# A change to a kernel

A Trainium2 kernel in raw Bass. Each change is traced through the code before it is run; then its result is given, and at the end why.

## The inputs

From the reference program:

~~~python
D_MODEL = 1024
BATCH = 1
SEQ = 256
DEPTH = 2
BLOCK = 128
EPS = 1e-6
NEG = -1e30
MLA_HEADS = 8
MLA_Q_RANK = 256
MLA_KV_RANK = 128
MLA_NOPE = 64
MLA_ROPE = 32
MLA_V = 64
MLA_WIDTH = MLA_HEADS * MLA_V
ROPE_THETA = 10000.0
SWA_HEADS = 8
SWA_KV_HEADS = 2
SWA_GROUP = SWA_HEADS // SWA_KV_HEADS
SWA_HEAD_DIM = 64
SWA_WINDOW = 128
SWA_WIDTH = SWA_HEADS * SWA_HEAD_DIM
SWA_KV_WIDTH = SWA_KV_HEADS * SWA_HEAD_DIM
DIFF_HEADS = 4
DIFF_HEAD_DIM = 64
DIFF_WIDTH = DIFF_HEADS * 2 * DIFF_HEAD_DIM
REL_BUCKETS = 32
REL_MAX_DIST = 128
REL_HEADS = SWA_HEADS + DIFF_HEADS
N_BRANCH = 3
IN_SPLITS = (MLA_Q_RANK, MLA_KV_RANK, MLA_ROPE, MLA_WIDTH,
             SWA_WIDTH, SWA_KV_WIDTH, SWA_KV_WIDTH, SWA_WIDTH,
             DIFF_WIDTH, DIFF_WIDTH, DIFF_WIDTH, DIFF_WIDTH,
             N_BRANCH * D_MODEL)
IN_COLS = sum(IN_SPLITS)
DEPTH_2 = 1
GRID_W = 64
CTX_LEN = 256
NA_HEAD_DIM = 64
N_NA_HEADS = (D_MODEL // 2) // NA_HEAD_DIM
NA_WIN_H = 8
NA_WIN_W = 16
def setup_inputs(seed=0):
    out = dict(first_inputs(seed))
    for name, value in second_inputs(seed + 1).items():
        if name != "x":
            out[name + "_2"] = value
    return out
def setup_inputs(seed=0):
    import zlib
    import numpy as np
    out = dict(_drawn_inputs(seed))
    spreads = {}
    factors = {'g_q': 2.696, 'sink': 8.0, 'g_post2_2': 4.34, 'na_rpb_2': 7.704}
    for name, (base, spread) in spreads.items():
        noise = np.random.default_rng([zlib.crc32(name.encode()), seed]).standard_normal(out[name].shape)
        drawn = base * np.exp(spread * noise) if base else spread * noise
        out[name] = jnp.asarray(drawn.astype(out[name].dtype))
    for name, factor in factors.items():
        out[name] = (out[name] * factor).astype(out[name].dtype)
    return out
~~~

## The kernel

This version passes the check below. Parts that the changes do not touch are left out, as marked.

~~~python
from contextlib import ExitStack
import math
import numpy as np
import concourse.bass as bass
from concourse import mybir
ALU = mybir.AluOpType
ACT = mybir.ActivationFunctionType
F32 = mybir.dt.float32
U32 = mybir.dt.uint32
AX_X = mybir.AxisListType.X
P = 128
D = 1024
S = 256
KT = D // P
TT = S // P
LAYERS = 2
EPS = 1e-6
NEG = -1e30
SPLIT = dict(cq=256, ckv=128, kr=32, za=512, qb=512, kb=128, vb=128, zb=512, qc=512, kc=512, vc=512, zc=512, g=3 * D)
COL, _o = {}, 0
for _k, _n in SPLIT.items():
    COL[_k] = _o
    _o += _n
IN_COLS = _o
MLA_H, NOPE, ROPE, VD = 8, 64, 32, 64
QK = NOPE + ROPE
BAND = 3 * P
REL = 512
SLOT = 4 * 512
RING = 6
MRING = 12
def layer_loads():
    loads = []
    def chunk(name, rows, c0, w):
        for r in range(0, rows, 512):
            loads.append((name, r, min(4, (rows - r) // P), c0, w))
# ... lines 37 to 56 left out
LOADS = layer_loads()
NLOAD = len(LOADS)
# ... lines 59 to 99 left out
JOBS = layer_jobs()
NJOB = len(JOBS)
BANKS = 3
assert NJOB % BANKS == 0, NJOB
FIRST_FILL = next(n for n, j in enumerate(JOBS) if j[0] == "z")
FIRST_WO = next(n for n, j in enumerate(JOBS) if j[0] == "wo")
JOB_OF = {}
for _n, _j in enumerate(JOBS):
    JOB_OF[_j[0], _j[1]] = _n
LAST_USER = {}
# ... lines 110 to 112 left out
UNITS = [("swa", h, 0) for h in range(8)] + [("diff", h, c) for h in range(4) for c in range(2)] + [("mla", h, 0) for h in range(8)]
NU = len(UNITS)
TURN = {}
# ... lines 116 to 118 left out
NTURN = len(TURN)
TICKS = NU + 1
def fill_jobs(t):
    n = FIRST_WO - FIRST_FILL
    return range(FIRST_FILL + t * n // TICKS, FIRST_FILL + (t + 1) * n // TICKS)
def tile_of(u):
    kind, h, _ = UNITS[u]
    if kind == "swa":
        return h // 2, h % 2 == 1
    if kind == "diff":
        return 4 + h, True
    return 8 + h // 2, h % 2 == 1
def pv_after(tile):
    return 2 * (tile + 1) if tile < 4 else 8 + tile - 3 if tile < 8 else 12 + 2 * (tile - 7)
def turns_upto(u):
    return sum(1 for x in TURN if x <= u)
def rotation(n, half):
    r = np.zeros((n, n), np.float32)
    for b in range(0, n, 2 * half):
        for i in range(half):
            r[b + i, b + half + i] = -1.0
            r[b + half + i, b + i] = 1.0
    return r.T.copy()
def bucket(rel):
    n = np.abs(rel)
    nf = np.maximum(n, 1).astype(np.float32)
    large = 8 + (np.log(nf / np.float32(8)) / np.float32(math.log(16.0)) * np.float32(8)).astype(np.int32)
    return np.where(rel > 0, 16, 0) + np.where(n < 8, n, np.minimum(large, 15))
# ... lines 147 to 189 left out
CONST, NCONST = {}, []
# ... lines 191 to 196 left out
def t5_onehot():
    rel = np.arange(REL) - 255
    b = bucket(rel)
    out = np.zeros((33, REL), np.float32)
    out[b, np.arange(REL)] = 1.0
    out[32] = np.where(np.abs(rel) <= 128, 0.0, NEG)
    return out
def na_onehot():
    qc, kc = np.arange(64)[:, None], np.arange(64)[None, :]
    dc = np.clip(kc - qc + 15, 0, 30)
    w0 = np.clip(qc - 8, 0, 48)
    out = np.zeros((32, 64, 64), np.float32)
    inside = (kc >= w0) & (kc < w0 + 16)
    out[np.where(inside, dc, 0), qc, kc] = inside
    out[31] = np.where(inside, 0.0, NEG)
    return out.reshape(32, 4096)
# ... lines 213 to 216 left out
NLV = _o
# ... lines 218 to 221 left out
NVV = _o
class Signal:
    def __init__(self, sem, per=0, base=0):
        self.sem, self.per, self.base, self.l, self.n = sem, per, base, 0, 0
    def enter(self, l):
        self.l, self.n = l, 0
    def at(self, l, k):
        assert not isinstance(l, int) or l * self.per + k + self.base > 0, "a wait that has nothing to wait for"
        assert isinstance(l, int) or k + self.base > 0, "a wait that may be against zero"
        return l * self.per + k + self.base
    def up(self):
        self.n += 1
        return 1
    def last(self):
        return self.at(self.l, self.n)
NA_H, HG_H, CH = 8, 4, 32
NCHUNK = 2 * S // CH
IN2 = {k: 512 * i for i, k in enumerate(("qn", "kn", "vn", "qh", "zf", "zb", "ih", "gh"))}
def second_loads():
    loads = []
    for c in range(12):
        for r in (0, 512):
            loads.append(("w_mod_2", r, 4, 512 * c, 512))
    for c in IN2.values():
        for r in (0, 512):
            loads.append(("w_in_2", r, 4, c, 512))
    for c in range(2):
        for r in (0, 512):
            loads.append(("w_out_2", r, 4, 512 * c, 512))
    return loads
LOADS2 = second_loads()
# ... lines 253 to 282 left out
JOB2 = {(j[0], j[1]): n for n, j in enumerate(JOBS2)}
LAST2 = {i: n for n, j in enumerate(JOBS2) for i in j[2]}
# ... lines 285 to 287 left out
def fill2(t):
    n = AFTER_FILL2 - FILL2
    return range(FILL2 + t * n // TICKS2, FILL2 + (t + 1) * n // TICKS2)
def chunk_at(d, p):
    return p if d == 0 else (7 - p if p < 8 else 23 - p)
NE, CAP, FF = 16, 32, 2752
HALF = FF // 2
PIECE = [(0, 512), (512, 512), (1024, HALF - 1024)]
DT = -(-HALF // P)
GROUP = P // CAP
MLOAD = 24 + 12
def down_tiles(i):
    return [(j, min(P, HALF - j * P)) for j in (2 * i, 2 * i + 1) if j < DT]
def blocks_kernel(nc, A, out):
    scr_t5 = nc.dram_tensor("t5_rows", (12, P, REL), F32, kind="Internal").ap()
    scr_na = nc.dram_tensor("na_rows", (120, 4096), F32, kind="Internal").ap()
    with ExitStack() as ctx:
        arena = ctx.enter_context(nc.sbuf_tensor("arena", [P, 53200], F32))
        psum = ctx.enter_context(nc.psum_tensor("banks", [P, 8, 512], F32))
        def sem(name):
            return ctx.enter_context(nc.semaphore(name))
        mark = [0]
        def take(n, at=None):
            if at is None:
                at = mark[0]
                mark[0] += n
                assert mark[0] <= 53200, mark[0]
            return arena[:, at:at + n]
        ring = take(RING * SLOT).rearrange("p (s n) -> p s n", s=RING)
        q0 = mark[0]
        G = take(24 * S)
        hT = take(8 * S)
# ... lines 320 to 341 left out
        E = take(3 * 512)
# ... lines 343 to 348 left out
        def C(name):
            later, a, b = CONST[name]
            return (cst2 if later else cst)[:, a:b]
        def V(name, i=0, n=None):
            a, b = VV[name]
            return vv[:, a + i:(b if n is None else a + i + n)]
        def L(name, i=0, n=None):
            a, b = LV[name]
            return lv[:, a + i:(b if n is None else a + i + n)]
        def view(t, a, b):
            return t.rearrange("p (a b) -> p a b", a=a, b=b)
        ident, ones = C("ident"), C("ones")
        xv, xnv = view(x, 2, D), view(xn, 2, D)
        Gv, hTv, zv = view(G, 24, S), view(hT, 8, S), view(zs, 12, S)
        MR = G[:, 0:3 * D]
# ... lines 364 to 370 left out
        NAH = arena[:, q0 + 24 * S:q0 + 24 * S + 4096]
        EN = G[:, 0:4096]
        T5 = E[:, 0:REL]
        T5S = E[:, REL:2 * REL]
        TAB = th[:, 0:12 + 120]
        ss, ms, rs = small[:, 0:2], small[:, 2:4], small[:, 4:6]
        AB = small[:, 8:40]
# ... lines 378 to 388 left out
        SB = [psum[:, 3, :], psum[:, 4, :]]
        TB, OB, MB = psum[:, 5, :], psum[:, 6, :], psum[:, 7, :]
        OBv = view(OB, 2, S)
        ring_full = [sem(f"ring_full{i}") for i in range(RING)]
        job_done = Signal(sem("product_done"), NJOB)
# ... lines 394 to 429 left out
        def enter(name, l):
            for s_ in by_engine[name]:
                s_.enter(l)
        def leave(name):
            for s_ in by_engine[name]:
                if s_.per and s_ is not job_done:
                    assert s_.n == s_.per, (s_.sem.name if hasattr(s_.sem, "name") else s_, name, s_.n, s_.per)
        def made(l, j):
            return (l + 1) * NJOB + j + 1
        def reader(j):
            return bank_read[j % BANKS].sem
        def free(l, j):
            return bank_read[j % BANKS].at(l, j // BANKS)
        def taken(l, j):
            return bank_read[j % BANKS].at(l, j // BANKS + 1)
        def dram(name, l, r, k, c0, w):
            return A[name][bass.ds(l, 1), r:r + k * P, c0:c0 + w].rearrange("o (k p) c -> p (o k) c", p=P)
        block = ctx.enter_context(nc.Block())
        @block.sync
        def _(sp):
            sp.sem_inc(job_done.sem, NJOB)
            for s_ in (*bank_read, misc_read, x_done, pt_done):
                sp.sem_inc(s_.sem, s_.base)
            with sp.Fori(0, LAYERS) as l:
                for i, (name, r, k, c0, w) in enumerate(LOADS):
                    if i < RING:
                        sp.wait_ge(job_done.sem, l * NJOB + LAST_USER[i - RING + NLOAD] + 1)
                    else:
                        sp.wait_ge(job_done.sem, (l + 1) * NJOB + LAST_USER[i - RING] + 1)
                    s_ = i % RING
                    sp.dma_start(view(ring[:, s_, 0:k * w], k, w), dram(name, l, r, k, c0, w)).then_inc(ring_full[s_], 16)
# ... lines 461 to 475 left out
                def slot(i):
                    if i not in waited:
                        waited.add(i)
                        pe.wait_ge(ring_full[i % RING], 16 * (l * (NLOAD // RING) + i // RING + 1))
                    _, _, k, _, w = LOADS[i]
                    return view(ring[:, i % RING, 0:k * w], k, w)
                def pair(b, i0, c0, rhs, rows=P):
                    for i in range(2):
                        for kt in range(8):
                            w = slot(i0 + kt // 4)[:, kt % 4, c0 + i * P:c0 + i * P + P]
                            mm = pe.matmul(b[:, i * S:i * S + S], w, rhs[:, kt, :], start=kt == 0, stop=kt == 7)
                    return mm
                def one(outp, i0, cols, rhs):
                    for kt in range(8):
                        mm = pe.matmul(outp, cols(slot(i0 + kt // 4)[:, kt % 4, :]), rhs[:, kt, :], start=kt == 0, stop=kt == 7)
                    return mm
# ... lines 492 to 596 left out
                def turn(u):
                    n = TURN[u]
                    pe.wait_ge(pn_done.sem, pn_done.at(l, u + 1))
                    pe.wait_ge(pt_done.sem, pt_done.at(l, n))
                    for kt in range(2):
                        for t in range(2):
                            mm = pe.transpose(TB[:, kt * S + t * P:kt * S + t * P + P],
                                              Ev[:, u % 3, t * S + kt * P:t * S + kt * P + P], ident)
                    mm.then_inc(t_done.sem, t_done.up())
                def values(u):
                    kind, h, _ = UNITS[u]
                    n, (m, _) = TURN[u], tile_of(u)
                    pe.wait_ge(pt_done.sem, pt_done.at(l, n + 1))
                    if m >= 2:
                        pe.wait_ge(o_read.sem, o_read.at(l, m - 1))
                    rows = slice(0, P) if kind == "diff" else slice(64 * (h % 2), 64 * (h % 2) + 64)
                    for kt in range(2):
                        v_ = (vbv[:, kt, 64 * (h // 4):64 * (h // 4) + 64] if kind == "swa" else
                              vcv[:, kt, h * P:h * P + P] if kind == "diff" else vmv[:, kt, h * 64:h * 64 + 64])
                        mm = pe.matmul(OBv[rows, m % 2, :], v_, pTv[:, n % 2, kt * S:kt * S + S], start=kt == 0, stop=kt == 1)
                    mm.then_inc(pv_done.sem, pv_done.up())
# ... lines 618 to 698 left out
                def copy_job(j, outp, inp, func=ACT.Copy, **kw):
                    act.wait_ge(job_done.sem, made(l, j))
                    nc.scalar.activation(outp, inp, func, **kw).then_inc(reader(j), 1)
# ... lines 702 to 744 left out
                def softmax_exp(u):
                    kind, h, c = UNITS[u]
                    act.wait_ge(mx_ready.sem, mx_ready.at(l, u + 1))
                    for t in range(2):
                        src = SB[u % 2][:, t * S:t * S + S] if kind == "mla" else Ev[:, u % 3, t * S:t * S + S]
                        ins = nc.scalar.activation(Ev[:, u % 3, t * S:t * S + S], src, ACT.Exp, bias=nmx[:, u % 3, t:t + 1],
                                                   scale=QK ** -0.5 if kind == "mla" else 1.0,
                                                   accum_out=den[:, u % 3, t:t + 1])
                    if kind == "swa":
                        ins = nc.scalar.activation(esink[:, u % 3, :], nmx[:, u % 3, :], ACT.Exp,
                                                   bias=L("sink", h, 1), scale=1.0)
                    ins.then_inc(exp_done.sem, exp_done.up())
# ... lines 757 to 796 left out
        def _(pool):
            pool.wait_ge(const_in, 32)
            minus_half = C("half")
            with pool.Fori(0, LAYERS) as l:
                enter("pool", l)
                def root(k, outp, inp):
                    pool.wait_ge(ms_ready.sem, ms_ready.at(l, k))
                    nc.gpsimd.tensor_tensor(outp, inp, minus_half[:, 0:inp.shape[1]], ALU.pow).then_inc(rs_ready.sem, rs_ready.up())
                root(1, rs, ms)
                root(2, rs4, ms4)
                for h in range(4):
                    if h >= 1:
                        pool.wait_ge(misc_done.sem, misc_done.at(l, 4 + 2 * (h - 1)))
                    root(3 + h, drs, dms)
                root(7, rs, ms)
                leave("pool")
        @block.vector
        def _(dve):
# ... lines 815 to 834 left out
            with dve.Fori(0, LAYERS) as l:
# ... lines 836 to 897 left out
                R = slice(NOPE, QK)
# ... lines 899 to 975 left out
                for t in range(TICKS):
# ... lines 977 to 979 left out
                    if t >= 11 and (t - 11) % 2 == 0 and (t - 11) // 2 < 4:
                        h = (t - 11) // 2
                        dve.wait_ge(misc_done.sem, misc_done.at(l, 3 + 2 * h))
                        if h >= 1:
                            dve.wait_ge(rs_ready.sem, rs_ready.at(l, 2 + h))
                        nc.vector.tensor_scalar(dms, MB[:, 0:2], EPS, None, ALU.add).then_inc(ms_ready.sem, ms_ready.up())
                    if t >= 12 and (t - 12) % 2 == 0 and (t - 12) // 2 < 4:
                        h = (t - 12) // 2
                        dve.wait_ge(misc_done.sem, misc_done.at(l, 4 + 2 * h))
                        nc.vector.tensor_tensor(zv[:, 4 + h, :], zv[:, 4 + h, :], MB[:, 0:S], ALU.mult).then_inc(misc_read.sem, misc_read.up())
                    for j in fill_jobs(t):
                        kind, n, _ = JOBS[j]
# ... lines 992 to 1009 left out
                for n in range(12):
                    j = JOB_OF["wo", n]
                    br, i2 = divmod(n, 4)
                    dve.wait_ge(job_done.sem, made(l, j))
                    if n == 0:
                        for i in range(12):
# ... lines 1016 to 1018 left out
                    if br == 0:
                        nc.vector.scalar_tensor_tensor(hT[:, a], gsl, 1.0, bank[j % BANKS], ALU.add, ALU.mult).then_inc(reader(j), 1)
                    else:
                        nc.vector.scalar_tensor_tensor(th[:, 0:512], gsl, 1.0, bank[j % BANKS], ALU.add, ALU.mult).then_inc(v_own.sem, v_own.up())
                        dve.wait_ge(v_own.sem, v_own.last())
                        dve.wait_ge(reader(JOB_OF["wo", n - 4]), taken(l, JOB_OF["wo", n - 4]))
                        nc.vector.tensor_tensor(hT[:, a], hT[:, a], th[:, 0:512], ALU.add).then_inc(reader(j), 1)
                        dve.wait_ge(reader(j), taken(l, j))
                for n in range(4):
                    j = JOB_OF["wout", n]
                    c, t = divmod(n, 2)
                    dve.wait_ge(job_done.sem, made(l, j))
                    nc.vector.tensor_copy(xnv[:, t, 512 * c:512 * c + 512], bank[j % BANKS]).then_inc(reader(j), 1)
                dve.wait_ge(ss_ready.sem, ss_ready.at(l, 3))
# ... lines 1033 to 1045 left out
        def at(a, n):
            return arena[:, a:a + n]
# ... lines 1048 to 1053 left out
        GH = qcT
        m2 = [b2]
        def take2(n):
            a = m2[0]
            m2[0] += n
            return at(a, n)
        G2 = take2(D)
        mix = take2(8 * S)
        vna = take2(2048)
        nab = take2(4096)
        EZ = take2(4096)
        qh = take2(1024)
        assert m2[0] <= b2 + 14848 - 162
        KK = [at(q0, 2048), at(q0 + 2048, 2048)]
        QD = [at(q0 + 4096, 1024), at(q0 + 5120, 1024)]
        KC = at(q0 + 6144, 4096)
        Kb, CS = KC[:, 0:2048], KC[:, 2048:4096]
        Vbd = [KC[:, 0:2048], KC[:, 2048:4096]]
        KD = [nab[:, 0:1024], nab[:, 1024:2048]]
        SX = [nab[:, 2048:3072], nab[:, 3072:4096]]
        KTb = vna[:, 0:1024]
        ST = vna[:, 1024:1536]
        AT = EZ[:, 0:2048]
        HG = EZ[:, 2048:3072]
        qT2v, qR2v, kzrv, kzcv = view(qT2, 4, S), view(qR2, 4, S), view(kzr, 8, S), view(kzc, 8, S)
        hcTv, cxv, mixv = view(hcT, 8, S), view(cx, 2, D), view(mix, 8, S)
        vnav, Vnv, GHv = view(vna, 4, 512), view(Vn, 4, 512), view(GH, 2, 512)
        nabv = nab.rearrange("p (t h k) -> p t h k", t=2, h=8)
        EZv = EZ.rearrange("p (d h t) -> p d h t", d=2, h=4)
        qhv = view(qh, 4, S)
        KKv, QDv, KDv = [view(a, 4, 512) for a in KK], [view(a, 4, S) for a in QD], [view(a, 4, S) for a in KD]
        Vbdv = [a.rearrange("p (t c v) -> p t c v", t=4, c=4) for a in Vbd]
        SXv = [view(a, 8, P) for a in SX]
        STv = ST.rearrange("p (d i v) -> p d i v", d=2, i=2)
        HGv = view(HG, 2, 512)
        rawk = E[:, 0:1024]
        OT = [TB, OB]
        sm2 = take(160, at=b2 + 14848 - 162)
        ss4 = s4
        mc2 = sm2[:, 0:64].rearrange("p (a b) -> p a b", a=32)
        AB1 = [sm2[:, 64:80], sm2[:, 80:96]]
        AB2 = sm2[:, 96:112]
        lb = sm2[:, 112:132]
        msn, rsn = sm2[:, 132:140], sm2[:, 140:148]
        nm2, dn2, rd2 = sm2[:, 148:151], sm2[:, 151:154], sm2[:, 154:157]
# ... lines 1099 to 1115 left out
        xd2 = Signal(sem("x_updated_2"))
        L2 = LAYERS
        def bank2(j):
            return bank[j % BANKS]
        @block.sync
        def _(sp):
            for i, (name, r, k, c0, w) in enumerate(LOADS2):
                if i < RING:
                    sp.wait_ge(job_done.sem, L2 * NJOB + LAST_USER[i - RING + NLOAD] + 1)
                else:
                    sp.wait_ge(job_done.sem, (L2 + 1) * NJOB + LAST2[i - RING] + 1)
                s_ = i % RING
                src = A[name][0, r:r + k * P, c0:c0 + w].rearrange("(k p) c -> p k c", p=P)
                sp.dma_start(view(ring[:, s_, 0:k * w], k, w), src).then_inc(ring_full[s_], 16)
        @block.tensor
        def _(pe):
            waited = set()
            def slot(i):
                if i not in waited:
                    waited.add(i)
                    pe.wait_ge(ring_full[i % RING], 16 * (L2 * (NLOAD // RING) + i // RING + 1))
                _, _, k, _, w = LOADS2[i]
                return view(ring[:, i % RING, 0:k * w], k, w)
            def job(j):
# ... lines 1140 to 1157 left out
                elif kind in ("cT", "xT2", "xT3"):
                    pe.wait_ge(xn2.sem, xn2.at(0, {"cT": 2, "xT2": 2, "xT3": 3}[kind]))
                    src = cxv if kind == "cT" else xnv
                    for i in range(2):
# ... lines 1162 to 1281 left out
        def _(act):
            act.wait_ge(x_done.sem, x_done.at(LAYERS, 0))
            act.dma_start(cst2, A["consts2"]).then_inc(cst2_in, 16)
            for j in range(12):
                act.wait_ge(job_done.sem, made(L2, j))
                nc.scalar.copy(MR2[:, 512 * j:512 * j + 512], bank2(j)).then_inc(reader(j), 1)
                if j == 0:
# ... lines 1289 to 1306 left out
            def out_job(j, outp, inp, func=ACT.Copy, **kw):
                act.wait_ge(job_done.sem, made(L2, j))
                nc.scalar.activation(outp, inp, func, **kw).then_inc(reader(j), 1)
            def modulated(kind, i, dst, ab):
                j = JOB2[kind, i]
                b = bank2(j)
                act.wait_ge(job_done.sem, made(L2, j))
                nc.scalar.activation(dst[:, 2 * i, :], b[:, 0:S], ACT.Identity, bias=ab[:, 2 * i:2 * i + 1],
                                     scale=ab[:, 8 + 2 * i:9 + 2 * i])
                nc.scalar.activation(dst[:, 2 * i + 1, :], b[:, S:2 * S], ACT.Identity, bias=ab[:, 2 * i + 1:2 * i + 2],
                                     scale=ab[:, 9 + 2 * i:10 + 2 * i]).then_inc(reader(j), 1)
# ... lines 1318 to 1331 left out
            for t in range(TICKS2):
                if t < UNITS2:
                    act.wait_ge(mx2.sem, mx2.at(0, t + 1))
                    nc.scalar.activation(Ev[:, t % 3, :], Ev[:, t % 3, :], ACT.Exp, bias=nm2[:, t % 3:t % 3 + 1],
                                         accum_out=dn2[:, t % 3:t % 3 + 1]).then_inc(ex2.sem, ex2.up())
                if t >= 1:
                    u = t - 1
# ... lines 1339 to 1342 left out
                for j in fill2(t):
# ... lines 1344 to 1347 left out
                    elif kind in ("zf", "zb"):
                        dst = EZv[:, int(kind == "zb"), 2 * (n % 2):2 * (n % 2) + 2, S * (n // 2):S * (n // 2) + S]
                        act.wait_ge(job_done.sem, made(L2, j))
                        nc.scalar.activation(dst, view(b, 2, S), ACT.Exp, scale=-1.0).then_inc(reader(j), 1)
                    elif kind == "ih":
# ... lines 1353 to 1364 left out
            for w in range(8):
                h, d = divmod(w, 2)
                j = JOB2["kkT", w]
                act.wait_ge(job_done.sem, made(L2, j))
                if h >= 1:
                    act.wait_ge(job_done.sem, made(L2, JOB2["kv", 8 * (h - 1) + 6 + d]))
                nc.scalar.copy(KTb[:, 512 * d:512 * d + 512], bank2(j)).then_inc(reader(j), 1)
            act.wait_ge(in2.sem, in2.at(0, 8))
            for t in range(2):
                nc.scalar.activation(th[:, 512 * t:512 * t + 512], OT[t], ACT.Square).then_inc(sq2.sem, sq2.up())
            for n in range(2):
                j = JOB2["oT", n]
                out_job(j, mix[:, 1024 + 512 * n:1024 + 512 * n + 512], bank2(j))
            for n in range(4):
                j = JOB2["wo2", n]
                c, t = divmod(n, 2)
                act.wait_ge(reader(j), taken(L2, j))
                if n == 3:
                    act.wait_ge(oa2.sem, oa2.last())
                ins = nc.scalar.activation(E[:, 512 * (n % 3):512 * (n % 3) + 512], xnv[:, t, 512 * c:512 * c + 512],
                                           ACT.Square, accum_out=s4[:, 2 * t + c:2 * t + c + 1])
                ins.then_inc((oa2 if n < 3 else sq2).sem, (oa2 if n < 3 else sq2).up())
            act.wait_ge(xd2.sem, xd2.at(0, 1))
            for t in range(2):
                ins = nc.scalar.activation(hT[:, D * t:D * t + D], xv[:, t, :], ACT.Square, accum_out=ss4[:, t:t + 1])
            ins.then_inc(sq2.sem, sq2.up())
            for i in (0, 2):
                modulated("xT3", i, hTv, AB2)
        @block.gpsimd
        def _(pool):
            pool.wait_ge(x_done.sem, x_done.at(LAYERS, 0))
            for t in range(2):
                for rq in range(2):
                    for h in range(NA_H):
                        src = bass.AP(tensor=scr_na.tensor, offset=(h * 15 + 7 - 2 * t - rq) * 4096,
                                      ap=[[64, 64], [4096, 4], [1, 64]])
                        pool.dma_start(nabv[64 * rq:64 * rq + 64, t, h, :].rearrange("p (a b) -> p a b", a=4), src).then_inc(nab_in, 16)
            half = C("half")
            pool.wait_ge(ms2.sem, ms2.at(0, 1))
            nc.gpsimd.tensor_tensor(rsn[:, 0:4], msn[:, 0:4], half[:, 0:4], ALU.pow).then_inc(rs2.sem, rs2.up())
            pool.wait_ge(qk2.sem, qk2.at(0, 2))
            nc.gpsimd.memset(KC, 0.0).then_inc(vz.sem, vz.up())
            pool.wait_ge(vz.sem, vz.last())
            for h in range(HG_H):
                if h >= 2:
                    pool.wait_ge(job_done.sem, (L2 + 1) * NJOB + JOB2["kv", 8 * (h - 2) + 7] + 1)
                for c in range(4):
                    r = slice(32 * c, 32 * c + 32)
                    ins = nc.gpsimd.tensor_copy(Vbdv[h % 2][r, :, c, :], Vnv[r, :, h * P:h * P + P])
                ins.then_inc(vb0.sem, vb0.up())
            pool.wait_ge(ms2.sem, ms2.at(0, 2))
            nc.gpsimd.tensor_tensor(rsn[:, 0:4], msn[:, 0:4], half[:, 0:4], ALU.pow).then_inc(rs2.sem, rs2.up())
            pool.wait_ge(ms2.sem, ms2.at(0, 3))
            nc.gpsimd.tensor_tensor(rsn[:, 4:8], msn[:, 4:8], half[:, 0:4], ALU.pow).then_inc(rs2.sem, rs2.up())
            for k in (4, 5):
                pool.wait_ge(ms2.sem, ms2.at(0, k))
                nc.gpsimd.tensor_tensor(rsn[:, 0:2], msn[:, 0:2], half[:, 0:2], ALU.pow).then_inc(rs2.sem, rs2.up())
        @block.vector
        def _(dve):
            l0, l1 = V("lbl", 0, 4), V("lbl", 4, 4)
            nc.vector.tensor_tensor(lb[:, 16:20], l0, l1, ALU.max).then_inc(own2.sem, own2.up())
            dve.wait_ge(own2.sem, own2.last())
            nc.vector.tensor_tensor(lb[:, 0:4], l0, lb[:, 16:20], ALU.subtract)
            nc.vector.tensor_tensor(lb[:, 4:8], l1, lb[:, 16:20], ALU.subtract).then_inc(lbs.sem, lbs.up())
            dve.wait_ge(sq2.sem, sq2.at(0, 2))
            nc.vector.tensor_scalar(msn[:, 0:4], ss4, 1.0 / D, EPS, ALU.mult, ALU.add).then_inc(ms2.sem, ms2.up())
            dve.wait_ge(rs2.sem, rs2.at(0, 1))
            nc.vector.tensor_scalar(xnv[:, 0, :], xv[:, 0, :], rsn[:, 0:1], None, ALU.mult).then_inc(xn2.sem, xn2.up())
            nc.vector.tensor_scalar(xnv[:, 1, :], xv[:, 1, :], rsn[:, 1:2], None, ALU.mult)
            nc.vector.tensor_scalar(cxv[:, 0, :], cxv[:, 0, :], rsn[:, 2:3], None, ALU.mult)
# ... lines 1435 to 1444 left out
            for i in range(8):
                j = JOB2["modT2", i]
                dve.wait_ge(job_done.sem, made(L2, j))
                part = bank2(j).rearrange("p (a k c) -> p a c k", a=4, k=4)[:, :, 0:2, :]
                nc.vector.tensor_reduce(mc2[:, 4 * i:4 * i + 4, :], part, AX_X, ALU.add).then_inc(reader(j), 1)
            for i in range(5, 8):
                dve.wait_ge(reader(JOB2["modT2", i]), taken(L2, JOB2["modT2", i]))
            for k, ab in enumerate((AB1[0], AB1[1])):
# ... lines 1453 to 1457 left out
                dve.wait_ge(own2.sem, own2.last())
            nc.vector.tensor_tensor(AB2[:, 0:8], mc2[:, 16:24, 0], V("bsh2"), ALU.add).then_inc(own2.sem, own2.up())
            dve.wait_ge(own2.sem, own2.last())
            nc.vector.tensor_tensor(AB2[:, 8:16], mc2[:, 24:32, 0], V("bsc2"), ALU.add).then_inc(own2.sem, own2.up())
            dve.wait_ge(own2.sem, own2.last())
            nc.vector.scalar_tensor_tensor(AB2[:, 8:16], AB2[:, 8:16], 1.0, V("gpre2"), ALU.add, ALU.mult).then_inc(cols2.sem, cols2.up())
            dve.wait_ge(row_in, 64)
            for n in range(4):
                j = JOB2["gate2", n]
                g_, r_ = ((G1, E[:, 0:D]), (G2, th))[n // 2]
                a = slice(512 * (n % 2), 512 * (n % 2) + 512)
                dve.wait_ge(job_done.sem, made(L2, j))
                nc.vector.tensor_tensor(r_[:, a], bank2(j), r_[:, a], ALU.add).then_inc(own2.sem, own2.up())
                dve.wait_ge(own2.sem, own2.last())
# ... lines 1472 to 1476 left out
            for kind, dst, ab in (("cT", hcTv, AB1[1]), ("xT2", hTv, AB1[0])):
                for i in (1, 3):
                    j = JOB2[kind, i]
                    b = bank2(j)
                    dve.wait_ge(job_done.sem, made(L2, j))
                    for k in range(2):
                        kt = 2 * i + k
# ... lines 1484 to 1486 left out
            for n in range(2):
                j = JOB2["tkc", n]
                b = view(bank2(j), 2, S)
                dve.wait_ge(job_done.sem, made(L2, j))
                nc.vector.tensor_copy(kzcv[0:64, 4 * n:4 * n + 4:2, :], b[0:64])
                nc.vector.tensor_copy(kzcv[64:P, 4 * n + 1:4 * n + 4:2, :], b[64:P]).then_inc(reader(j), 1)
            two = lambda a: a.unsqueeze(1).to_broadcast([P, 2, S])
            for kind in ("rq", "rk"):
                for n in range(2):
                    j = JOB2[kind, n]
                    dve.wait_ge(job_done.sem, made(L2, j))
                    tmp = view(th[:, 0:512], 2, S)
                    nc.vector.tensor_tensor(tmp, view(bank2(j), 2, S), two(C("sinna")), ALU.mult).then_inc(own2.sem, own2.up())
# ... lines 1500 to 1581 left out
            for k in range(4):
                j = JOB2["A", k]
                dve.wait_ge(job_done.sem, made(L2, j))
                mask = C("low" if k < 2 else "high").unsqueeze(1).to_broadcast([P, 4, P])
                nc.vector.tensor_tensor(view(AT[:, 512 * k:512 * k + 512], 4, P), view(bank2(j), 4, P), mask, ALU.mult).then_inc(reader(j), 1)
            for h in range(HG_H):
                for s_ in range(4):
                    js = [JOB2["kv", 8 * h + 2 * s_ + d] for d in range(2)]
                    for j in js:
                        dve.wait_ge(job_done.sem, made(L2, j))
                    last = 3 if s_ < 3 else 2
                    for cc in range(last + 1):
# ... lines 1594 to 1628 left out
            for n in range(4):
                j = JOB2["wo2", n]
                c, t = divmod(n, 2)
                dve.wait_ge(job_done.sem, made(L2, j))
                nc.vector.tensor_copy(xnv[:, t, 512 * c:512 * c + 512], bank2(j)).then_inc(reader(j), 1)
            dve.wait_ge(sq2.sem, sq2.at(0, 5))
# ... lines 1635 to 1637 left out
            nc.vector.tensor_scalar(msn[:, 0:2], ss, 1.0 / D, EPS, ALU.mult, ALU.add).then_inc(ms2.sem, ms2.up())
            dve.wait_ge(rs2.sem, rs2.at(0, 4))
            for t in range(2):
                nc.vector.scalar_tensor_tensor(xnv[:, t, :], xnv[:, t, :], rsn[:, t:t + 1], G1, ALU.mult, ALU.mult).then_inc(own2.sem, own2.up())
                dve.wait_ge(own2.sem, own2.last())
                ins = nc.vector.tensor_tensor(xv[:, t, :], xv[:, t, :], xnv[:, t, :], ALU.add)
            ins.then_inc(xd2.sem, xd2.up())
            dve.wait_ge(sq2.sem, sq2.at(0, 6))
            nc.vector.tensor_scalar(msn[:, 0:2], ss4[:, 0:2], 1.0 / D, EPS, ALU.mult, ALU.add).then_inc(ms2.sem, ms2.up())
            dve.wait_ge(rs2.sem, rs2.at(0, 5))
            nc.vector.tensor_scalar(xnv[:, 0, :], xv[:, 0, :], rsn[:, 0:1], None, ALU.mult)
            nc.vector.tensor_scalar(xnv[:, 1, :], xv[:, 1, :], rsn[:, 1:2], None, ALU.mult).then_inc(xn2.sem, xn2.up())
            for i in (1, 3):
                j = JOB2["xT3", i]
                b = bank2(j)
                dve.wait_ge(job_done.sem, made(L2, j))
                for k in range(2):
                    kt = 2 * i + k
                    ins = nc.vector.tensor_scalar(hTv[:, kt, :], b[:, k * S:k * S + S], AB2[:, 8 + kt:9 + kt],
                                                  AB2[:, kt:kt + 1], ALU.mult, ALU.add)
                ins.then_inc(reader(j), 1)
        mring = arena[:, 0:MRING * SLOT].rearrange("p (s n) -> p s n", s=MRING)
        m3 = [b2 + D]
        def take3(n):
            a = m3[0]
            m3[0] += n
            assert m3[0] <= b2 + 14848 - 162
            return at(a, n)
        OH = view(take3(2 * NE * CAP), 2, NE * CAP)
        SPR = view(take3(2 * NE * CAP), 2, NE * CAP)
        aff = view(take3(2 * NE), 2, NE)
        affT, affW = take3(S), take3(S)
        vals, idxf = take3(CAP), take3(CAP)
        idxu = take3(CAP).bitcast(U32)
        REP = view(take3(2 * P), 2, P)
        own_slot = view(take3(2 * NE), 2, NE)
        wr = view(take3(8 * NE), 8, NE)
        xsT = view(take3(8 * P), 8, P)
        GT = view(take3(2 * S), 2, S)
# ... lines 1677 to 1679 left out
        Y = take3(D)
        zero = take3(P)
        acc = [SB[0], SB[1], TB, OB]
        moe_full = [sem(f"expert_slot_full{i}") for i in range(MRING)]
        wr_in = sem("router_weights_in")
        routed = Signal(sem("router_product"))
# ... lines 1686 to 1690 left out
        xs_ready, hid_ready, gt_ready, yv_ready = (Signal(sem(n), k, b) for n, k, b in (
            ("gathered_ready", 2, 0), ("hidden_ready", 12, 0), ("scatter_ready", 4, 0), ("y_copied_vector", 4, 1)))
        tha_ready, ht_ready, ya_ready = (Signal(sem(n), k, b) for n, k, b in (
            ("expert_tanh", 12, 0), ("hidden_copied", 12, 1), ("y_copied_scalar", 4, 1)))
        own3 = Signal(sem("vector_step_3"), 12)
        fin_a, fin_v, fin_p = Signal(sem("final_scalar")), Signal(sem("final_vector")), Signal(sem("final_root"))
        out_done = sem("output_written")
        @block.sync
        def _(sp):
            sp.sem_inc(dn_done.sem, 6)
            for s_ in (ht_ready, ya_ready, yv_ready):
                sp.sem_inc(s_.sem, s_.base)
            with sp.Fori(0, NE // GROUP) as q:
                for e4 in range(GROUP):
                    for i in range(MLOAD):
                        if i < 12:
                            sp.wait_ge(dn_done.sem, q * dn_done.per + 6 * e4 + i // 2 + 1)
                            if e4 == 0 and i < RING:
                                last = max(m for m in range(len(LOADS2)) if m % RING == i)
                                sp.wait_ge(job_done.sem, (L2 + 1) * NJOB + LAST2[last] + 1)
                            elif e4 == 0:
                                sp.wait_ge(routed.sem, 1)
                        else:
                            sp.wait_ge(gu_done.sem, q * gu_done.per + 3 * e4 + (i - 12) // 8 + 1)
                        s_ = i % MRING
                        if i < 24:
                            pc, kh, g = i // 8, i // 4 % 2, i % 4
                            c0, w = PIECE[pc]
                            src = A["w_gate_2" if g < 2 else "w_up_2"][0, bass.ds(q * GROUP + e4, 1), 512 * kh:512 * kh + 512,
                                                                       (g % 2) * HALF + c0:(g % 2) * HALF + c0 + w]
                            sp.dma_start(view(mring[:, s_, 0:4 * w], 4, w),
                                         src.rearrange("o (k p) c -> p (o k) c", p=P)).then_inc(moe_full[s_], 16)
                        else:
                            hf, i2 = divmod(i - 24, 6)
                            tiles = down_tiles(i2)
                            rows = tiles[0][1]
                            r0 = hf * HALF + tiles[0][0] * P
                            src = A["w_down_2"][0, bass.ds(q * GROUP + e4, 1), r0:r0 + sum(x_[1] for x_ in tiles), :]
                            sp.dma_start(view(mring[0:rows, s_, 0:len(tiles) * D], len(tiles), D),
                                         src.rearrange("o (k p) c -> p (o k) c", p=rows)).then_inc(moe_full[s_], 16)
            for t in range(2):
                sp.wait_ge(fin_v.sem, fin_v.at(0, 2 * t + 4))
                sp.dma_start(out[0, t * P:t * P + P, :], xv[:, t, :]).then_inc(out_done, 16)
            sp.wait_ge(out_done, 32)
        @block.tensor
        def _(pe):
            pe.wait_ge(wr_in, 16)
            for i in range(4):
                pe.wait_ge(reader(JOB2["xT3", i]), taken(L2, JOB2["xT3", i]))
            for t in range(2):
                for kt in range(8):
                    mm = pe.matmul(MB[:, t * NE:t * NE + NE], hTv[:, kt, t * P:t * P + P], wr[:, kt, :], start=kt == 0, stop=kt == 7)
            mm.then_inc(routed.sem, routed.up())
            pe.wait_ge(zeroed3.sem, zeroed3.at(0, 1))
            for a_ in acc:
                pe.matmul(a_, zero, G2[:, 0:512], start=True, stop=True)
            pe.wait_ge(rv.sem, rv.at(0, 3))
            for t in range(2):
                mm = pe.transpose(MB[0:NE, t * P:t * P + P], aff[:, t, :], ident)
            mm.then_inc(routed.sem, routed.up())
            pe.wait_ge(rv.sem, rv.at(0, 5))
            pe.matmul(MB, ones[0:NE, :], SPR[0:NE, 0, :], start=True, stop=True).then_inc(routed.sem, routed.up())
            pe.wait_ge(rv.sem, rv.at(0, 6))
            for k in range(2):
                mm = pe.matmul(MB[:, NE * k:NE * k + NE], REP[0:NE, k, :], ident[0:NE, 0:NE], start=True, stop=True)
            mm.then_inc(routed.sem, routed.up())
            pe.wait_ge(rv.sem, rv.at(0, 7))
            with pe.Fori(0, NE // GROUP) as q:
                for s_ in (gx_done, gu_done, tt_done, dn_done, sc_done):
                    s_.enter(q)
                for i in range(2):
                    copied = ya_ready if i == 0 else yv_ready
                    pe.wait_ge(copied.sem, copied.at(q, 0))
                    for k in range(4):
                        for t in range(2):
                            kt = 4 * i + k
                            mm = pe.matmul(bank[i][:, k * P:k * P + P], xnv[:, t, kt * P:kt * P + P],
                                           OH[:, t, bass.ds(q * P, P)], start=t == 0, stop=t == 1)
                    mm.then_inc(gx_done.sem, gx_done.up())
                def slot(e4, i, rows=P, n=4, w=512):
                    pe.wait_ge(moe_full[i % MRING], 16 * (q * (GROUP * 3) + 3 * e4 + i // MRING + 1))
                    return view(mring[0:rows, i % MRING, 0:n * w], n, w)
                def scatter(e4):
                    pe.wait_ge(ya_ready.sem, ya_ready.at(q, e4 + 1))
                    pe.wait_ge(yv_ready.sem, yv_ready.at(q, e4 + 1))
                    pe.wait_ge(gt_ready.sem, gt_ready.at(q, e4 + 1))
                    for t in range(2):
                        for c in range(2):
                            mm = pe.matmul(acc[2 * t + c], GT[:, e4 % 2, t * P:t * P + P], Y[:, 512 * c:512 * c + 512],
                                           start=False, stop=False, skip_group_check=True)
                    mm.then_inc(sc_done.sem, sc_done.up())
                def turn(e4, pc):
                    n = 3 * e4 + pc
                    pe.wait_ge(hid_ready.sem, hid_ready.at(q, n + 1))
                    pe.wait_ge(ht_ready.sem, ht_ready.at(q, n))
                    c0, w = PIECE[pc]
                    for b in range(0, w, P):
                        r = min(P, w - b)
                        mm = pe.transpose(MB[0:r, b:b + P], hid[:, c0 + b:c0 + b + r], ident)
                    mm.then_inc(tt_done.sem, tt_done.up())
# ... lines 1791 to 1833 left out
        def _(act):
            act.dma_start(wr, A["w_router_2"][0].rearrange("(k p) e -> p k e", p=P)).then_inc(wr_in, 16)
            act.wait_ge(rv.sem, rv.at(0, 1))
            for t in range(2):
                ins = nc.scalar.activation(aff[:, t, :], MB[:, NE * t:NE * t + NE], ACT.Exp, bias=rsn[:, t:t + 1],
                                           accum_out=rsn[:, 2 + t:3 + t])
            ins.then_inc(ra.sem, ra.up())
            with act.Fori(0, NE // GROUP) as q:
                for s_ in (tha_ready, ht_ready, ya_ready):
                    s_.enter(q)
                def tanh(e4, pc):
                    c0, w = PIECE[pc]
                    act.wait_ge(gu_done.sem, gu_done.at(q, 3 * e4 + pc + 1))
                    nc.scalar.activation(thm[0:64, c0:c0 + w], bank[pc][0:64, 0:w], ACT.Tanh, scale=0.5).then_inc(tha_ready.sem, tha_ready.up())
                def copy(e4, pc):
                    n = 3 * e4 + pc
                    _, w = PIECE[pc]
                    full, rest = divmod(w, P)
                    act.wait_ge(tt_done.sem, tt_done.at(q, n + 1))
                    d_ = 4 * pc
                    ins = nc.scalar.copy(hTv3[:, d_:d_ + full, :], view(MB, 4, P)[:, 0:full, 0:64])
                    if rest:
                        ins = nc.scalar.copy(hTv3[0:rest, d_ + full, :], MB[0:rest, P * full:P * full + 64])
                    ins.then_inc(ht_ready.sem, ht_ready.up())
                for e4 in range(GROUP):
                    tanh(e4, 0)
                    tanh(e4, 1)
                    copy(e4, 0)
                    tanh(e4, 2)
                    copy(e4, 1)
                    copy(e4, 2)
                    act.wait_ge(dn_done.sem, dn_done.at(q, 6 * e4 + 6 + 6))
                    nc.scalar.copy(Y[:, 0:512], bank[0]).then_inc(ya_ready.sem, ya_ready.up())
            act.wait_ge(sc_done.sem, sc_done.at(NE // GROUP, 0))
            for t in range(2):
                for c in range(2):
                    n = 2 * t + c
                    nc.scalar.activation(hidT[:, 0:512] if n == 0 else (thm, sg, hid)[n - 1][:, 0:512], acc[n],
                                         ACT.Square, accum_out=s4[:, n:n + 1]).then_inc(fin_a.sem, fin_a.up())
        @block.gpsimd
        def _(pool):
            pool.wait_ge(xd2.sem, xd2.at(0, 1))
            nc.gpsimd.memset(hid, 0.0)
            nc.gpsimd.memset(zero, 0.0).then_inc(zeroed3.sem, zeroed3.up())
            pool.wait_ge(fin_v.sem, fin_v.at(0, 2))
            nc.gpsimd.tensor_tensor(rsn[:, 0:2], msn[:, 0:2], C("half")[:, 0:2], ALU.pow).then_inc(fin_p.sem, fin_p.up())
        @block.vector
        def _(dve):
            dve.wait_ge(routed.sem, routed.at(0, 1))
            nc.vector.tensor_reduce(rsn[:, 0:2], view(MB[:, 0:2 * NE], 2, NE), AX_X, ALU.max).then_inc(own2.sem, own2.up())
            dve.wait_ge(own2.sem, own2.last())
            nc.vector.tensor_scalar(rsn[:, 0:2], rsn[:, 0:2], -1.0, None, ALU.mult).then_inc(rv.sem, rv.up())
# ... lines 1886 to 1888 left out
            for t in range(2):
                nc.vector.tensor_scalar(aff[:, t, :], aff[:, t, :], rsn[:, 4 + t:5 + t], None, ALU.mult).then_inc(rv.sem, rv.up())
            dve.wait_ge(routed.sem, routed.at(0, 2))
            cur, nxt = affT[0:NE, :], affW[0:NE, :]
            nc.vector.tensor_copy(cur, MB[0:NE, 0:S]).then_inc(own2.sem, own2.up())
# ... lines 1894 to 1957 left out
    def cols(a):
        return a.reshape(-1, P).T
    def rows(a):
        return np.broadcast_to(a.reshape(1, -1), (P, a.size))
# ... lines 1962 to 1987 left out
def kernel(**inputs):
    import concourse.bacc as _bacc
    from concourse.bass_utils import run_bass_kernel_spmd as _run
    nc = _bacc.Bacc("TRN2", target_bir_lowering=False, num_devices=1)
    arrays, access = {}, {}
    for name, a in lay_out(inputs).items():
        arrays[f"in_{name}_dram"] = a
        access[name] = nc.dram_tensor(f"in_{name}_dram", a.shape, mybir.dt.from_np(a.dtype), kind="ExternalInput").ap()
    out = nc.dram_tensor("out_0_dram", (1, S, D), F32, kind="ExternalOutput").ap()
    blocks_kernel(nc, access, out)
    r = _run(nc, [arrays], core_ids=[0])
    return r.results[0]["out_0_dram"]
~~~

## The check

Each version is built for the chip and then run in the instruction-level simulator with its race detector on. The run must end, and the outputs must be finite and agree with the reference within bounds. A version can fail by a data race, a semaphore race, a deadlock, NaN or inf, wrong values, a read of memory that it has not written, or a refusal by the build. The simulator fills memory that was never written with NaN and refuses most reads of bytes that still belong to an earlier tile.

## Change 1, to the kernel above

~~~diff
--- before.py
+++ after.py
@@ -1706,13 +1706,13 @@
                         if i < 12:
                             sp.wait_ge(dn_done.sem, q * dn_done.per + 6 * e4 + i // 2 + 1)
                             if e4 == 0 and i < RING:
-                                last = max(m for m in range(len(LOADS2)) if m % RING == i)
-                                sp.wait_ge(job_done.sem, (L2 + 1) * NJOB + LAST2[last] + 1)
+                                sp.wait_ge(job_done.sem, made(L2, JOB2["oT", 0]))
                             elif e4 == 0:
-                                sp.wait_ge(routed.sem, 1)
+                                last = max(m for m in range(len(LOADS2)) if m % RING == i - RING)
+                                sp.wait_ge(job_done.sem, made(L2, LAST2[last]))
                         else:
                             sp.wait_ge(gu_done.sem, q * gu_done.per + 3 * e4 + (i - 12) // 8 + 1)
-                        s_ = i % MRING
+                        s_ = (i + RING) % MRING
                         if i < 24:
                             pc, kh, g = i // 8, i // 4 % 2, i % 4
                             c0, w = PIECE[pc]
@@ -1768,8 +1768,9 @@
                                            OH[:, t, bass.ds(q * P, P)], start=t == 0, stop=t == 1)
                     mm.then_inc(gx_done.sem, gx_done.up())
                 def slot(e4, i, rows=P, n=4, w=512):
-                    pe.wait_ge(moe_full[i % MRING], 16 * (q * (GROUP * 3) + 3 * e4 + i // MRING + 1))
-                    return view(mring[0:rows, i % MRING, 0:n * w], n, w)
+                    s_ = (i + RING) % MRING
+                    pe.wait_ge(moe_full[s_], 16 * (q * (GROUP * 3) + 3 * e4 + i // MRING + 1))
+                    return view(mring[0:rows, s_, 0:n * w], n, w)
                 def scatter(e4):
                     pe.wait_ge(ya_ready.sem, ya_ready.at(q, e4 + 1))
                     pe.wait_ge(yv_ready.sem, yv_ready.at(q, e4 + 1))
~~~

### Trace

1. The diff, in order.
 - Hunk 1a, sync queue, `e4 == 0 and i < RING`: the wait becomes `made(L2, JOB2["oT", 0])` on `job_done`.
 - Hunk 1b, `elif e4 == 0` (i = 6..11): the wait on `routed` is gone. In its place is `job_done` against `LAST2[last]` with `m % RING == i - RING`.
 - Hunk 1c: the slot becomes `s_ = (i + RING) % MRING`, touching `mring` and `moe_full[s_]`.
 - Hunk 2, tensor queue: `slot` uses the same rotated index for the wait and for the view.

2. Slot arithmetic. RING = 6, MRING = 12, MLOAD = 36. Load i = 0 goes to slot 6, i = 5 to 11, i = 6 to 0, i = 11 to 5, i = 12 to 6, i = 24 to 6 and i = 35 to 5. Do producer and consumer agree? Sync and PE both compute `(i + RING) % MRING`, and each slot takes three loads per expert (i, i+12, i+24). For slot 6, e4 = 0, q = 0 the waits are 16, 32, 48. At e4 = 3, q = 1 and i = 24 the value is 16 * (12 + 9 + 2 + 1) = 384, the 24th load of that slot. The counts agree.

3. Reuse inside the expert loop. Load i = 0 of the next expert goes to slot 6, which held load 24. The wait `6 * e4 + i // 2 + 1` on `dn_done` depends on i alone, and loads i and i + 24 share a slot under the rotation too. Load 12 goes to slot 6 after load 0, guarded by `gu_done` with `(i - 12) // 8 + 1` = 1. Load 35 waits for (35 - 12) // 8 + 1 = 3. The pairing i against i - 12 is the same, so the rotation by itself opens no reuse hole.

4. Loads i = 6..11 at e4 = 0. They land in slots 0..5, which are the old `ring` (arena columns 0 to 12287). For i = 6 the residue is 0 and the slot is 0; for i = 11 the residue is 5 and the slot is 5. `made(L2, j)` is `(L2 + 1) * NJOB + j + 1`, the same value that the removed expression used. The last PE reader of each ring slot is therefore waited for. This half closes.

5. Loads i = 0..5 at e4 = 0, q = 0. They land in slots 6..11, columns 12288 to 24575. What lives there? `ring = take(RING * SLOT)` takes 6 * 2048 = 12288 columns, so `q0` = 12288. `G = take(24 * S)` is columns 12288 to 18431, which are slots 6, 7 and 8. `hT = take(8 * S)` is columns 18432 to 20479. Slot 9 begins at 9 * 2048 = 18432 and ends at 20479, so slot 9 is exactly `hT`.

6. Which load fills slot 9? i = 3, since 3 + 6 = 9. It is `w_gate_2`, piece 0, kh = 0, g = 3 // 1 % 4 = 3, so it comes from `w_up_2`. Its width is 512, hence 4 * 512 = 2048 columns: all of `hT`, on all 128 partitions.

7. What must that DMA wait for? `dn_done` at 0 + 0 + 3 // 2 + 1 = 2 is met by `sp.sem_inc(dn_done.sem, 6)`. Then comes `job_done` at `made(L2, JOB2["oT", 0])`. Loads 0, 1 and 2 wait for the same job and smaller `dn_done` values. No other load of the second block stands on the sync queue before it except those of `LOADS2`.

8. Is `hT` finished with when job "oT", 0 is done? The scalar block's order says otherwise. After `out_job` for "oT", 0 and 1 it goes through the four "wo2" jobs, waits for `xd2`, and then writes `nc.scalar.activation(hT[:, D * t:D * t + D], xv[:, t, :], ACT.Square, ...)` for t = 0 and 1. That is the full 2048 columns of `hT`. Next `modulated("xT3", i, hTv, AB2)` writes `hTv` for i = 0 and 2, and the vector block writes `hTv[:, kt, :]` for "xT3" 1 and 3. Last, the PE's router product reads `hTv[:, kt, t * P:t * P + P]`.

9. Could something order the DMA against these writes all the same? For the DMA to be first, ACT, DVE or PE would have to know that it has landed, as by a wait on `moe_full[9]`, before touching `hT`. The printed ACT and DVE lines contain no such wait before these writes. The PE waits on `moe_full` in `slot(e4, i)`, inside the expert loop, after the router matmuls. For the DMA to be last, sync would have to wait for `routed` or for a later signal that follows it, and the wait for `routed` was the one removed. `job_done` at "oT", 0 is an input to the out-projection and precedes the residual update, so it implies neither `xd2` nor `xT3`.

10. Do later sync waits help? Load i = 6 and on wait for last users among `LOADS2`, the final "wo2" products at best. They stand after load 3 on the queue and in any case say nothing of `xT3`. A DMA already issued is not held back by a later wait.

11. Outcome of the overlap. If the weights land first, the Square and the `xT3` activations overwrite slot 9. The PE then passes `moe_full[9]` >= 16 at once and multiplies by activations instead of `w_up_2`. If they land later, the router product reads weights. Either way there are unordered write against write and write against read accesses to columns 18432 to 20479. As the Trainium skill's DMA page says, a transfer's landing is known only by its completion semaphore, and nobody touching `hT` waits for it.

12. Remaining places. `JOB2["oT", 0]` is a valid key, since the scalar block uses `JOB2["oT", n]`. The order of jobs in `second_jobs` is left out, but the ACT order in step 8 places "oT" before "wo2" and "xT3". What else of the second block lies in slots 10 and 11 depends partly on left-out allocations. No deadlock appears: the new waits are met by jobs that need no expert weight. Shapes and bounds of the views are unchanged.

13. Weighing. The ring half and the semaphore counts hold. The fault is load i = 3 into slot 9, released at "oT", 0 while `hT` is still to be written by ACT and DVE and read by PE. No schedule contains an ordering edge, so the race detector should report it before wrong values are compared. The forecast is a data race.

Verdict before the run: it fails with a data race (chance of passing: 3 in 100).

### Result

The version failed with a data race.

~~~text
RaceCondition: Single-core race (core 0)
WRITE(arena) without proper synchronization with prior op WRITE(arena) that updates expert_slot_full9 to 16, but this WRITE only waited on expert_slot_full9 >= 0. The prior op is SDMA packets on HWDGE queue of SP (qSPDynamicHW) engines 0,1,2,3,4,5,6,7,8,9,10,11,12,13,14,15 (#155 on engine 0).
Prior Instruction I-5944 :  SP DMACopy wait:S[product_done]>=350 out=[dt.float32@arena_set+18432:[[53200, 128], [512, 4], [1, 512]], R64[SP_bcreg0_lo:SP_bcreg0_hi]] in=[dt.float32@in_w_up_2_dram_set:R[SP_tmp_5934][[2752, 128], [352256, 4], [1, 512]], R64[SP_bcreg0_lo:SP_bcreg0_hi]] queue=qSPDynamicHW mode=Copy oob_is_err=True cce_op=AluOpType.bypass single_packet=False ant_dge_precooked=True  update:S[expert_slot_full9]+=16
Current Instruction I-5087 : ACT Activation wait:S[x_updated_2]>=1 out=[dt.float32@arena_set+18432:[[53200, 128], [1, 1024]], dt.float32@arena_set+31877:[[53200, 128], [1, 1]]] in=[dt.float32@arena_set+25600:[[53200, 128], [1, 1024]], 0, 1, 0] func=ActivationFunctionType.Square 
~~~

## Trying a fix

Steps 8 and 9 found it: `I-5944` is load i = 3 into slot 9 (`arena_set+18432`), its queue past `product_done` >= 350; `I-5087` is ACT's first Square into `hT` after the `xd2` wait. Slots 9 to 11 need `routed`; the early release can stay for slots 6 to 8, exactly `G`.

~~~diff
--- before.py
+++ after.py
@@ -1706,6 +1706,8 @@
                         if i < 12:
                             sp.wait_ge(dn_done.sem, q * dn_done.per + 6 * e4 + i // 2 + 1)
-                            if e4 == 0 and i < RING:
+                            if e4 == 0 and i < 24 * S // SLOT:
                                 sp.wait_ge(job_done.sem, made(L2, JOB2["oT", 0]))
+                            elif e4 == 0 and i < RING:
+                                sp.wait_ge(routed.sem, 1)
                             elif e4 == 0:
                                 last = max(m for m in range(len(LOADS2)) if m % RING == i - RING)
~~~

24 * 256 // 2048 = 3, so loads 0 to 2 keep the early release. Loads 3 to 5 wait for the router product, the last reader of `hT`, which needs no expert weight, so no deadlock arises. Slot order and semaphore counts stay. The remaining risk is a left-out access to `G` after "oT", 0. The printed `KK` and `QD` uses appear finished by then, and the run reported no conflict there before the Square. Chance of passing: 88 in 100.

The patched version passed the check.

The patched version passed (not run on a chip), so the fault is cured with the rotation kept. Early release of slots 6 to 8 still rests on left-out uses of `G`. The printed lines only define `KK` and `QD`; their uses are in left-out lines, so the try's words about printed uses have no support in the code shown. "Slots 9 to 11 need `routed`": the runs show it for slot 9 only; slots 10 and 11 are a guess, though in queue order loads 4 and 5 follow load 3 anyway. Given up: the early start of loads 3 to 11, the `ring` half included.

## Why change 1 failed

A new owner may take columns only after the last access under the old name. The rule comes from the code and the run, and the Trainium skill's DMA page adds that only the full completion count says that data has landed. Before the change, `sp.wait_ge(routed.sem, 1)` guarded these slots. A chip can be harmed (not run): early weights are overwritten before the expert matmuls read them, and weights that land after the `xT3` writes but before the router product has read `hT` spoil its input. Weights that land after that read do no harm, a case that step 11 leaves out.

The trace in hindsight. The forecast was right. Steps 5 to 9 decided it, and they hold in substance; slips in steps 6 and 7 are named below.

False steps:
- Step 3, "depends on `i` alone": the quoted value `6 * e4 + i // 2 + 1` contains `e4`, and the wait adds `q * dn_done.per`.
- Step 6, "It is `w_gate_2`": g = 3, so the source is `w_up_2` only, as the same sentence ends.
- Step 7, "Loads 0, 1 and 2 wait for the same job and smaller `dn_done` values": loads 0 and 1 wait for 1, but load 2 waits for 2 // 2 + 1 = 2, like load 3.
- Step 10, "Load i = 6 and on wait for last users among `LOADS2`": only loads 6 to 11 do, and from load 12 on the wait is on `gu_done`.

Step 12 left slots 10 and 11 open. The patched version fills them behind `routed`, so its pass does not show whether the earlier release was safe there.

To carry over. When a change sends a load to other columns or releases it at another event, work out the columns of each slot and find every writer and reader of the old buffer, under its own name, that may not be finished at the release. The load must be ordered after all of them, including scratch outputs such as a Square.
